# A change to a kernel

A Trainium2 kernel in raw Bass. Each change is traced through the code before it is run; then its result is given, and at the end why.

## The inputs

From the reference program:

~~~python
D_MODEL = 1024
BATCH = 1
SEQ = 512
DEPTH = 2
MLSTM_HEADS = 4
MLSTM_QK_DIM = 64
MLSTM_V_DIM = 128
MLSTM_QK_W = MLSTM_HEADS * MLSTM_QK_DIM
MLSTM_W = MLSTM_HEADS * MLSTM_V_DIM
MLSTM_CHUNK = 128
QK_CONV = 4
FORGET_BIAS = 3.0
ATTN_HEADS = 8
ATTN_KV_HEADS = 2
ATTN_HEAD_DIM = 64
ATTN_W = ATTN_HEADS * ATTN_HEAD_DIM
ATTN_KV_W = ATTN_KV_HEADS * ATTN_HEAD_DIM
WINDOW = 128
ROPE_THETA = 10000.0
MIX_W = MLSTM_W + ATTN_W
SPLITS = (MLSTM_QK_W, MLSTM_QK_W, MLSTM_W, MLSTM_W, 2 * MLSTM_HEADS, ATTN_W, ATTN_KV_W, ATTN_KV_W)
IN_W = sum(SPLITS)
D_FF = 2816
FFN_CONV = 3
EPS = 1e-6
GRID_W = 64
CTX_LEN = 256
D_MIX = D_MODEL
HEAD_DIM = 64
POOL_GROUPS = 4
POOL_WINDOWS = (2, 4, 8, 16)
POOL_DIM = D_MIX // 4
POOL_GROUP_DIM = POOL_DIM // POOL_GROUPS
NA_HEADS = (D_MIX - POOL_DIM) // 2 // HEAD_DIM
NA_DIM = NA_HEADS * HEAD_DIM
NA_KH = 8
NA_KW = 16
RET_HEADS = (D_MIX - POOL_DIM - NA_DIM) // HEAD_DIM
RET_DIM = RET_HEADS * HEAD_DIM
RET_CHUNK = 128
CONV_W = 3
def setup_inputs(seed=0):
    out = dict(first_inputs(seed))
    for name, value in second_inputs(seed + 1).items():
        if name != "x":
            out[name + "_2"] = value
    return out
def setup_inputs(seed=0):
    import zlib
    import numpy as np
    out = dict(_drawn_inputs(seed))
    spreads = {}
    factors = {'attn_sinks': 2.714,
     'b_mod_2': 3.808,
     'norm1_g_2': 8.0,
     'pool_scale_2': 8.0,
     'na_rpb_2': 31.717,
     'ret_decay_fwd_2': 3.651,
     'ret_decay_bwd_2': 3.618,
     'ret_gn_g_2': 8.0,
     'norm2_g_2': 8.0,
     'conv_b_2': 8.0,
     'final_g_2': 8.083}
    for name, (base, spread) in spreads.items():
        noise = np.random.default_rng([zlib.crc32(name.encode()), seed]).standard_normal(out[name].shape)
        drawn = base * np.exp(spread * noise) if base else spread * noise
        out[name] = __import__('jax').numpy.asarray(drawn.astype(out[name].dtype))
    for name, factor in factors.items():
        out[name] = (out[name] * factor).astype(out[name].dtype)
    return out
~~~

## The kernel

This version passes the check below. Parts that the changes do not touch are left out, as marked.

~~~python
from contextlib import ExitStack
import numpy as np
import concourse.bass as bass
from concourse import mybir
F32 = mybir.dt.float32
F32R = mybir.dt.float32r
ALU = mybir.AluOpType
ACT = mybir.ActivationFunctionType
AX = mybir.AxisListType
P = 128
D = 1024
DC = D // P
SEQ = 512
CTX = 256
TOK = SEQ + CTX
DEPTH = 2
EPS = 1e-6
FF = 2816
HALF = FF // P // 2
# ... lines 20 to 22 left out
NK, NV, RK, RV, PO, NQ, RQ, RG = 0, 3, 6, 9, 12, 14, 17, 20
# ... lines 24 to 26 left out
RET_H = 6
# ... lines 28 to 48 left out
        self.sem = ctx.enter_context(nc.semaphore(name))
        self.base = 0
        self.n = 0
    def at(self, n):
        return n + self.base
# ... lines 54 to 68 left out
def at(i, n=1):
    return slice(i, i + n) if isinstance(i, int) else bass.ds(i, n)
def build(nc, a, out):
    ctx = ExitStack()
    with ctx:
        base = (nc.sbuf_base + 31) // 32 * 32
        used = [base]
        def sb(name, shape, dt=F32, offset=None):
            size = 4 * int(np.prod(shape[1:]))
            if offset is None:
                offset = used[0]
                used[0] += (size + 31) // 32 * 32
            return nc.alloc_sbuf_tensor_at(name, shape, dt, offset=offset)
        def room(size):
            offset = used[0]
# ... lines 84 to 90 left out
        o_stage = used[0]
# ... lines 92 to 119 left out
        Z = sb("Z", [P, N2, TOK], offset=o_big)
# ... lines 121 to 126 left out
        PS = [ctx.enter_context(nc.psum_tensor(f"PS{i}", [P, 1024], F32)) for i in range(4)]
        sig = {}
        def S(name):
            if name not in sig:
                sig[name] = Signal(nc, ctx, name)
            return sig[name]
        def block():
            return nc.Block(no_gpsimd_drain=True)
        def done(**counts):
            for name, n in counts.items():
                S(name).base += n
                S(name).n = 0
        def load(pairs):
            loaded = S("small_loaded")
            with block() as b:
                @b.sync
                def _(sp):
                    for dst, src in pairs:
                        sp.dma_start(dst, src).then_inc(loaded.sem, 16)
                    sp.wait_ge(loaded.sem, loaded.at(16 * len(pairs)))
# ... lines 147 to 176 left out
        def split_high(act, g, s, size):
            act.wait_ge(loaded[s].sem, loaded[s].at((g - s) * 8 + 16))
            act.activation(WH[s][:, 0:size], STAGE[s][:, 0:size], ACT.Copy).then_inc(w_hi.sem, 1)
# ... lines 180 to 190 left out
        def stream_act(act, segments):
            for seg, g, after in place(segments):
# ... lines 193 to 203 left out
                def hidden(t, s, j):
# ... lines 205 to 213 left out
                    if s == 1:
# ... lines 215 to 217 left out
                        act.activation(seg.gh[:, at(j), 0:tokens].rearrange("p a t -> p (a t)"),
                                       CV[:, 0:tokens], ACT.Copy).then_inc(g_hi.sem, 1)
# ... lines 220 to 309 left out
        def normed_stream(segments, tokens, scale, shift, fresh=False, gain=None):
# ... lines 311 to 316 left out
            with block() as b:
                @b.sync
                def _(sp):
                    stream_sync(sp, segments)
# ... lines 321 to 351 left out
                def _(dve):
                    if gain:
                        dve.wait_ge(rstd_done.sem, rstd_done.at(1))
                        y_scaled = S("y_scaled")
                        for c in range(DC + 1):
# ... lines 357 to 360 left out
                            if c:
                                dve.wait_ge(y_scaled.sem, y_scaled.at(c))
                                dve.tensor_tensor(X[:, c - 1, 0:SEQ], X[:, c - 1, 0:SEQ], Y[:, c - 1, :],
                                                  ALU.add).then_inc(added.sem, 1)
# ... lines 365 to 392 left out
                def _(pe):
                    if fresh:
                        if gain:
                            pe.wait_ge(log_done.sem, log_done.at(1))
                        for c in range(DC):
                            pe.wait_ge(sq_done.sem, sq_done.at(c + 1))
                            for t0, tn in rs:
                                ins = pe.matmul(PS[2][:, t0:t0 + tn], MEAN[:], SQ[c % 2][:, t0:t0 + tn],
                                                start=(c == 0), stop=(c == DC - 1))
                            ins.then_inc(sq_summed.sem, 1)
                    sq_done.base += sq0
                    stream_pe(pe, segments)
                    sq_done.base -= sq0
# ... lines 406 to 410 left out
        def update_x(gain):
            y_scaled = S("y_scaled")
            with block() as b:
                @b.scalar
                def _(act):
                    rstd_act(act, 1, SEQ, 0)
                @b.vector
                def _(dve):
                    dve.wait_ge(rstd_done.sem, rstd_done.at(1))
                    for c in range(DC + 1):
                        if c < DC:
                            dve.scalar_tensor_tensor(out=Y[:, c, :], in0=Y[:, c, :], scalar=gain(c),
                                                     in1=RSTD[:, 0:SEQ], op0=ALU.mult,
                                                     op1=ALU.mult).then_inc(y_scaled.sem, 1)
                        if c:
                            dve.wait_ge(y_scaled.sem, y_scaled.at(c))
                            dve.tensor_tensor(X[:, c - 1, 0:SEQ], X[:, c - 1, 0:SEQ], Y[:, c - 1, :],
                                              ALU.add).then_inc(added.sem, 1)
            done(log_done=1, rstd_done=1, y_scaled=DC, added=DC)
        def split_stream(src, chunks, tokens, segments):
            first = segments[0]
            first.ready = (h_lo, 0)
            with block() as b:
                @b.sync
                def _(sp):
                    stream_sync(sp, segments)
                @b.scalar
                def _(act):
                    for c, z in enumerate(chunks):
                        act.activation(HH[:, c, 0:tokens], src[:, z, 0:tokens], ACT.Copy).then_inc(h_hi.sem, 1)
                        if c == 3:
                            split_high(act, 0, 0, first.size)
                    split_high(act, 1, 1, first.size)
                    stream_act(act, segments)
                @b.vector
                def _(dve):
                    for c, z in enumerate(chunks):
                        dve.wait_ge(h_hi.sem, h_hi.at(c + 1))
                        dve.tensor_tensor(HL[:, c, 0:tokens], src[:, z, 0:tokens],
                                          HH[:, c, 0:tokens].bitcast(F32), ALU.subtract).then_inc(h_lo.sem, 1)
                        if c == 3:
                            split_low(dve, 0, 0, first.size)
                    split_low(dve, 1, 1, first.size)
                    stream_dve(dve, segments)
                @b.tensor
                def _(pe):
                    stream_pe(pe, segments)
            done(**stream_counts(segments), h_hi=DC, h_lo=DC)
        def region(offset, size):
            at_, end = [offset], offset + size
            def take(name, shape):
                o = at_[0]
                at_[0] += (4 * int(np.prod(shape[1:])) + 31) // 32 * 32
                assert at_[0] <= end, (name, at_[0], end)
                return sb(name, shape, offset=o)
            return take
# ... lines 467 to 504 left out
        def mod_copy(act, g, ps):
# ... lines 506 to 508 left out
            act.activation(MROW[0:2, :], ps[0:2, 0:3 * P], ACT.Copy).then_inc(mod_copied.sem, 1)
# ... lines 510 to 524 left out
                def _(dve):
                    mod_add(dve, l, MLSTM_TILES.start, MOD_N, MOD_LATE).then_inc(mod_sum.sem, 1)
                    dve.wait_ge(mod_sum.sem, mod_sum.at(1))
                    for dst, scale, gain in ((A1S[l], 1, V2_N1), (A2S[l], 4, V2_N2)):
                        dve.scalar_tensor_tensor(
                            out=dst[:], in0=MOD[:, scale * DC:(scale + 1) * DC, :], scalar=1.0,
                            in1=VEC[:, gain:gain + DC].unsqueeze(2).broadcast_to([P, DC, 2]),
                            op0=ALU.add, op1=ALU.mult)
            done(mod_sum=1)
        def mix1_prepare(VEC, l):
            vt_ps, vt_free, rot_ps, rot_free = S("vt_ps"), S("vt_free"), S("rot_ps"), S("rot_free")
            own_done, conv_done = S("own_done"), S("conv_done")
            rope = [AQ1, AQ1 + 1, AQ1 + 2, AQ1 + 3, AK1]
            with block() as b:
                @b.sync
                def _(sp):
                    mod_sync(sp, l, PREPARE_TILES)
                @b.tensor
                def _(pe):
                    pe.matmul(PS[3][0:4, 0:SEQ], CST1[:, C1_SELF:C1_SELF + 4], Z1[:, GT1, :],
                              start=True, stop=True)
                    for i in range(4):
                        if later(i - 1):
                            pe.wait_ge(vt_free.sem, vt_free.at(i - 1))
# ... lines 549 to 551 left out
                        ins.then_inc(vt_ps.sem, 1)
                    for i in range(4):
                        ins = pe.transpose(PS[2][:, i * P:i * P + P], Z1[:, AV1, i * P:i * P + P], IDENT)
                    ins.then_inc(vt_ps.sem, 1)
                    mod_rows(pe, 0, MOD_EARLY)
                    for n, c in enumerate(rope):
# ... lines 558 to 560 left out
                        if later(n - 1):
                            pe.wait_ge(rot_free.sem, rot_free.at(n - 1))
                        pe.matmul(PS[n % 2 + 2][:, SEQ:2 * SEQ], CST1[:, C1_RP:C1_RP + P], Z1[:, c, :],
                                  start=True, stop=True).then_inc(rot_ps.sem, 1)
                @b.scalar
                def _(act):
                    for i in range(4):
                        act.wait_ge(vt_ps.sem, vt_ps.at(i + 1))
                        act.activation(VT[:, i, :], PS[i % 2][:, 0:SEQ], ACT.Copy).then_inc(vt_free.sem, 1)
# ... lines 570 to 573 left out
                    act.wait_ge(vt_ps.sem, vt_ps.at(5))
                    act.activation(AVT[:].rearrange("p a b -> p (a b)"), PS[2][:, 0:SEQ],
                                   ACT.Copy).then_inc(vt_free.sem, 1)
# ... lines 577 to 584 left out
                def _(dve):
                    conv_done, rot_step = S("conv_done"), S("rot_step")
                    for c in range(4):
                        dve.wait_ge(own_done.sem, own_done.at(c + 1))
                        for k in range(3):
                            d = 3 - k
                            dve.scalar_tensor_tensor(
                                out=QK[:, c, d:SEQ], in0=Z1[:, c, 0:SEQ - d],
                                scalar=VEC[:, V1_CW + c * 4 + k:V1_CW + c * 4 + k + 1],
                                in1=QK[:, c, d:SEQ], op0=ALU.mult, op1=ALU.add).then_inc(conv_done.sem, 1)
                            dve.wait_ge(conv_done.sem, conv_done.next())
                    for n, c in enumerate(rope):
                        dve.wait_ge(rot_ps.sem, rot_ps.at(n + 1))
                        dve.tensor_tensor(HT[:], PS[n % 2 + 2][:, SEQ:2 * SEQ],
                                          CST1[:, C1_SIN:C1_SIN + SEQ], ALU.mult).then_inc(rot_free.sem, 1)
                        dve.tensor_tensor(Z1[:, c, :], Z1[:, c, :], CST1[:, C1_COS:C1_COS + SEQ],
                                          ALU.mult).then_inc(rot_step.sem, 1)
                        dve.wait_ge(rot_step.sem, rot_step.next())
                        dve.wait_ge(rot_free.sem, rot_free.at(n + 1))
                        dve.tensor_tensor(Z1[:, c, :], Z1[:, c, :], HT[:], ALU.add).then_inc(rot_step.sem, 1)
                        dve.wait_ge(rot_step.sem, rot_step.next())
            done(vt_ps=5, vt_free=5, rot_ps=5, rot_free=5, own_done=4, conv_done=12, rot_step=10)
        def mix1_gates(VEC, l):
            abs_done, exp_done, ln_done, scans, gt_ps = (S("abs_done"), S("exp_done"), S("ln_done"),
                                                         S("scan_step"), S("gt_ps"))
            with block() as b:
                @b.vector
                def _(dve):
                    scan_step = S("scan_step")
                    dve.tensor_scalar(LI[0:4, :], Z1[0:4, GT1, :], VEC[0:4, V1_GI:V1_GI + 1], None, ALU.add)
                    dve.tensor_scalar(XF[0:4, :], PS[3][0:4, 0:SEQ], VEC[0:4, V1_GF:V1_GF + 1],
                                      None, ALU.add).then_inc(scan_step.sem, 1)
# ... lines 617 to 623 left out
                    dve.tensor_tensor_scan(CUM[0:4, :], ONE4[0:4, :], XF[0:4, :], 0.0,
                                           ALU.mult, ALU.add).then_inc(scan_step.sem, 1)
# ... lines 626 to 638 left out
                def _(sp):
                    mod_sync(sp, l, GATE_TILES)
                @b.scalar
                def _(act):
                    act.wait_ge(scans.sem, scans.at(1))
                    act.activation(AB[0:4, :], XF[0:4, :], ACT.Abs).then_inc(abs_done.sem, 1)
                    act.wait_ge(abs_done.sem, abs_done.at(1))
                    act.activation(AB[0:4, :], AB[0:4, :], ACT.Exp, scale=-1.0).then_inc(exp_done.sem, 1)
                    act.wait_ge(exp_done.sem, exp_done.at(1))
                    act.activation(AB[0:4, :], AB[0:4, :], ACT.Ln, bias=ONES[0:4, 0:1]).then_inc(ln_done.sem, 1)
                    for g in (2, 3, 4):
                        mod_copy(act, g, MOD_EARLY)
                @b.tensor
                def _(pe):
                    for g in (2, 3):
                        mod_turn(pe, g - 1, MOD_EARLY)
                        mod_rows(pe, g, MOD_EARLY)
                    pe.wait_ge(scans.sem, scans.at(5))
                    for i in range(4):
                        ins = pe.transpose(PS[3][:, SEQ + 4 * i:SEQ + 4 * i + 4],
                                           GG[0:4, i * P:i * P + P], IDENT[0:4, 0:4])
                    ins.then_inc(gt_ps.sem, 1)
                    mod_turn(pe, 3, MOD_EARLY)
                    mod_rows(pe, 4, MOD_EARLY)
                    mod_turn(pe, 4, MOD_EARLY)
            done(scan_step=7, abs_done=1, exp_done=1, ln_done=1, gt_ps=1)
        def mlstm(VEC, l):
            names = ("bc_ps", "em_done", "w_exp", "w_done", "s_ps", "p_done", "pv_done", "den_step",
                     "hsq_done", "hms_ps", "hln_done", "hrstd", "head_out")
            bc_ps, em_done, w_exp, w_done, s_ps, p_done, pv_done, den_step, hsq, hms, hln, hrstd, head_out = (
                S(n) for n in names)
            NB = SEQ // P
            N = 4 * NB
            with block() as b:
                @b.sync
                def _(sp):
                    mod_sync(sp, l, MLSTM_TILES)
                @b.tensor
                def _(pe):
                    def rows(h):
                        sel = CST1[0:4, C1_SELH + h * P:C1_SELH + (h + 1) * P]
                        if later(h):
                            pe.wait_ge(w_exp.sem, w_exp.at(NB * h))
# ... lines 682 to 685 left out
                    def scores(n):
# ... lines 687 to 690 left out
                        pe.matmul(PS[1][:, q:q + SEQ - i * P], QK[r:r + 64, 2 + h // 2, i * P:i * P + P],
                                  QK[r:r + 64, h // 2, i * P:SEQ], start=True, stop=True).then_inc(s_ps.sem, 1)
# ... lines 693 to 698 left out
                    for n in range(N):
# ... lines 700 to 712 left out
                        pe.matmul(PS[2][:, SEQ + i * P:], ONES[:], w,
                                  start=(i == 0), stop=(i == NB - 1)).then_inc(pv_done.sem, 1)
# ... lines 715 to 755 left out
                def _(pool):
                    for n in range(N):
                        pool.wait_ge(w_exp.sem, w_exp.at(n + 1))
                        pool.affine_select(out=WT[n % 2][:, 0:P], in_=WT[n % 2][:, 0:P],
                                           compare_op=ALU.is_ge, fill=0.0, base=0, pattern=[[1, P]],
                                           channel_multiplier=-1).then_inc(w_done.sem, 1)
                @b.vector
                def _(dve):
                    def weigh(h, i):
                        n, q = NB * h + i, (i % 2) * SEQ
                        dve.wait_ge(s_ps.sem, s_ps.at(n + 1))
# ... lines 767 to 772 left out
                    def divide(h):
                        dve.wait_ge(pv_done.sem, pv_done.at(NB * (h + 1)))
# ... lines 775 to 808 left out
        def window_attention(VEC, l):
            names = ("s_ps", "masked", "max_step", "exp_done", "sink_exp", "norm_step", "pt_ps",
                     "pt_done", "pv_done", "o_done")
            s_ps, masked, max_step, exp_done, sink_exp, norm_step, pt_ps, pt_done, pv_done, o_done = (
# ... lines 813 to 818 left out
            with block() as b:
                @b.sync
                def _(sp):
                    mod_sync(sp, l, WINDOW_TILES)
                @b.tensor
                def _(pe):
                    def scores(u):
# ... lines 826 to 835 left out
                        ins.then_inc(s_ps.sem, 1)
# ... lines 837 to 871 left out
                def _(act):
                    def turned(u):
# ... lines 874 to 877 left out
                        act.activation(PTT[u % 2][:, b0:], PS[2][:, b0:], ACT.Copy).then_inc(pt_done.sem, 1)
# ... lines 879 to 893 left out
                def _(dve):
                    max_step, norm_step = S("max_step"), S("norm_step")
                    def masked_max(u):
# ... lines 897 to 899 left out
                        dve.wait_ge(s_ps.sem, s_ps.at(u + 1))
# ... lines 901 to 903 left out
                        dve.scalar_tensor_tensor(
                            out=PW[u % 2][:, :, lo:],
                            in0=PS[u % 2][:].rearrange("p (j s) -> p j s", j=4)[:, :, lo:],
                            scalar=0.125, in1=mask, op0=ALU.mult, op1=ALU.add).then_inc(masked.sem, 1)
# ... lines 908 to 914 left out
                        dve.tensor_tensor(SE[u % 2], MXV[u % 2], sink, ALU.add).then_inc(max_step.sem, 1)
# ... lines 916 to 924 left out
                    for u, (n, kv) in enumerate(units):
# ... lines 926 to 930 left out
                        dve.tensor_tensor(SUMS[u % 2], SUMS[u % 2], SE[u % 2], ALU.add).then_inc(norm_step.sem, 1)
# ... lines 932 to 957 left out
        def pooling_and_gather(tokens, VEC, layer):
            vt_ps, vt_free, vg_done, small_loaded = S("vt_ps"), S("vt_free"), S("vg_done"), S("small_loaded")
# ... lines 960 to 962 left out
            with block() as b:
                @b.gpsimd
                def _(pool):
                    pool.memset(PP[0][:], 0.0).then_inc(pads.sem, 1)
                @b.sync
                def _(sp):
                    for dst, src in ((INV[:], a["const_pool"]), (PWM[:], a["pool_w"][layer]), (CNM[:], a["const_na"])):
                        sp.dma_start(dst, src).then_inc(small_loaded.sem, 16)
                    sp.wait_ge(small_loaded.sem, small_loaded.at(48))
                @b.scalar
                def _(act):
                    def gather(k):
                        if later(2 * k - 2):
                            act.wait_ge(vt_ps.sem, vt_ps.at(2 * k - 2))
# ... lines 977 to 985 left out
                    act.activation(ZERO[:], ZERO[:], ACT.Copy).then_inc(copied.sem, 1)
                    gather(1)
                    for g in range(10):
                        act.wait_ge(vt_ps.sem, vt_ps.at(g + 1))
                        act.activation(VTN[:, g, :], PS[g % 2][:, 0:3 * P], ACT.Copy).then_inc(vt_free.sem, 1)
                        if g % 2 and g // 2 + 2 < 4:
                            gather(g // 2 + 2)
                    for c in range(3):
                        for k in range(4):
                            act.activation(QP[:, c, k * P:k * P + P].rearrange("p (r g) -> p r g", r=8),
                                           grid(Z[:, NQ + c, 0:SEQ], (0, 8), 16 * k, 16), ACT.Copy, scale=0.125)
                    if tokens == TOK:
                        act.activation(QP[:, :, SEQ:TOK], Z[:, NQ:NQ + 3, SEQ:TOK], ACT.Copy, scale=0.125)
                    act.wait_ge(y_ps.sem, y_ps.at(2))
                    for c in range(2):
                        for t0, tn in rs:
                            act.activation(Z[:, PO + c, t0:t0 + tn], PS[2 + c][:, t0:t0 + tn], ACT.Copy,
                                           scale=VEC[:, V2_PS + c:V2_PS + c + 1])
                @b.vector
                def _(dve):
                    pool_step = S("pool_step")
                    dve.wait_ge(copied.sem, copied.at(1))
                    N = PADN
                    dve.tensor_tensor(PP[1][:, :, 1:N], PP[0][:, :, 0:N - 1], PP[0][:, :, 1:N], ALU.add).then_inc(pool_step.sem, 1)
                    dve.wait_ge(pool_step.sem, pool_step.next())
                    for i, d in ((2, 1), (3, 2), (4, 4)):
                        dve.tensor_tensor(PP[i][:, :, 2 * d:N - 2 * d + 1], PP[i - 1][:, :, d:N - 3 * d + 1],
                                          PP[i - 1][:, :, 3 * d:N - d + 1], ALU.add).then_inc(pool_step.sem, 1)
# ... lines 1014 to 1024 left out
                    for c in range(2):
                        dve.tensor_tensor(PU[:, c, 0:tokens], PU[:, c, 0:tokens],
                                          Z[:, PO + c, 0:tokens], ALU.subtract).then_inc(pool_step.sem, 1)
                        dve.wait_ge(pool_step.sem, pool_step.next())
                @b.tensor
                def _(pe):
                    for g in range(10):
                        if later(g - 1):
                            pe.wait_ge(vt_free.sem, vt_free.at(g - 1))
                        pe.wait_ge(vg_done.sem, vg_done.at(min(g // 2 + 1, 4)))
                        for c in range(3):
                            if g < 8:
                                src = SQ[g // 2 % 2][:, c * PAIR + (g % 2) * P:c * PAIR + (g % 2) * P + P]
                            else:
                                src = Z[:, NV + c, SEQ + (g - 8) * P:SEQ + (g - 7) * P]
                            ins = pe.transpose(PS[g % 2][:, c * P:c * P + P], src, IDENT)
                        ins.then_inc(vt_ps.sem, 1)
# ... lines 1042 to 1048 left out
            done(pads=1, copied=1, pool_step=4 + 4 * len(rs) + 2, y_ps=2, vt_ps=10, vt_free=10, vg_done=4,
                 small_loaded=48)
        h3 = region(o_h, 2 * DC * TOK * 4)
# ... lines 1052 to 1055 left out
        def neighborhood(bias, layer, tokens):
# ... lines 1057 to 1059 left out
            names = ("s_ps", "masked", "max_step", "exp_done", "norm_step", "pt_ps", "pt_done",
                     "pv_done", "o_done", "bias_done")
            s_ps, masked, max_step, exp_done, norm_step, pt_ps, pt_done, pv_done, o_done, bias_done = (
                S(n) for n in names)
            bias_in = [S("bias_in0"), S("bias_in1")]
# ... lines 1065 to 1069 left out
            with block() as b:
                @b.sync
                def _(sp):
                    small_loaded = S("small_loaded")
                    for h in range(NA_H):
                        if h == 2:
                            sp.dma_start(CR[:], a["const_ret"]).then_inc(small_loaded.sem, 16)
                        if later(4 * (h - 1)):
                            sp.wait_ge(masked.sem, masked.at(4 * (h - 1)))
                        sp.dma_start(BM[h % 2][:], bias[layer * NA_H + h]).then_inc(bias_in[h % 2].sem, 16)
                    sp.wait_ge(small_loaded.sem, small_loaded.at(16))
                @b.gpsimd
                def _(pool):
                    for h in range(NA_H):
                        pool.wait_ge(bias_in[h % 2].sem, bias_in[h % 2].at(16 * (h // 2 + 1)))
                        pool.tensor_tensor(BM[h % 2][:], BM[h % 2][:], CNM[:], ALU.add).then_inc(bias_done.sem, 1)
                @b.tensor
                def _(pe):
                    def scores(u):
# ... lines 1089 to 1092 left out
                        if local(k):
                            q = QP[r:r + 64, h // 2, k * P:k * P + P]
                            pe.matmul(score_bank(u)[:, 0:PAIR].rearrange("p (a b) -> p a b", b=SPAN), q,
                                      grid(Z[r:r + 64, NK + h // 2, 0:SEQ], (0, 8), COL0[k], SPAN),
# ... lines 1097 to 1099 left out
                        pe.matmul(score_bank(u)[:, PAIR:SEQ], q, Z[r:r + 64, NK + h // 2, SEQ:TOK],
                                  start=True, stop=True).then_inc(s_ps.sem, 1)
# ... lines 1102 to 1116 left out
                    for u, (h, k) in enumerate(units):
# ... lines 1118 to 1130 left out
                def _(act):
                    def turned(u):
# ... lines 1133 to 1136 left out
                        act.activation(PTN[u % 2][:, lo:], PS[2][:, o + lo:o + SEQ], ACT.Copy).then_inc(pt_done.sem, 1)
                    for u, (h, k) in enumerate(units):
# ... lines 1139 to 1148 left out
                def _(dve):
                    norm_step = S("norm_step")
                    def masked_max(u):
                        h, k = units[u]
                        lo = 0 if local(k) else PAIR
                        dve.wait_ge(s_ps.sem, s_ps.at(u + 1))
                        if local(k):
                            dve.wait_ge(bias_done.sem, bias_done.at(h + 1))
                            dve.tensor_tensor(score_bank(u)[:, 0:PAIR], score_bank(u)[:, 0:PAIR],
                                              BM[h % 2][:, k * PAIR:k * PAIR + PAIR],
                                              ALU.add).then_inc(masked.sem, 1)
# ... lines 1160 to 1164 left out
                    def store_rows(u):
# ... lines 1166 to 1169 left out
                        if local(k):
                            dst = grid(Z[r:r + 64, NQ + h // 2, 0:SEQ], (0, 8), 16 * k, 16)
                            src = PS[3][r:r + 64, o:o + P].rearrange("p (r c) -> p r c", c=16)
                        else:
                            dst = Z[r:r + 64, NQ + h // 2, SEQ + (k - 4) * P:SEQ + (k - 3) * P]
                            src = PS[3][r:r + 64, o:o + P]
                        dve.tensor_copy(dst, src).then_inc(o_done.sem, 1)
                    masked_max(0)
                    for u, (h, k) in enumerate(units):
# ... lines 1179 to 1182 left out
                        dve.reciprocal(SUMS[u % 2], SUMS[u % 2]).then_inc(norm_step.sem, 1)
                        dve.wait_ge(norm_step.sem, norm_step.next())
                        dve.tensor_scalar(PN[u % 2][:, lo:], PN[u % 2][:, lo:], SUMS[u % 2], None, ALU.mult).then_inc(norm_step.sem, 1)
                        dve.wait_ge(norm_step.sem, norm_step.next())
                        if u > 1:
                            store_rows(u - 2)
                    store_rows(U - 2)
                    store_rows(U - 1)
            done(s_ps=U, masked=24, max_step=U, exp_done=U, norm_step=2 * U, pt_ps=U, pt_done=U,
                 pv_done=U, o_done=U, bias_done=NA_H, bias_in0=48, bias_in1=48, small_loaded=16)
# ... lines 1193 to 1206 stand in the diff
            rot_ps, rot_free, vt_ps, vt_free = S("rot_ps"), S("rot_free"), S("vt_ps"), S("vt_free")
# ... lines 1208 to 1213 stand in the diff
                        if later(n - 1):
                            pe.wait_ge(rot_free.sem, rot_free.at(n - 1))
                        pe.matmul(PS[n % 2 + 2][:, 0:SEQ], RROT, Z[:, c, 0:SEQ],
                                  start=True, stop=True).then_inc(rot_ps.sem, 1)
                    for g, (_, chunk, t0) in enumerate(jobs):
                        if later(g - 1):
                            pe.wait_ge(vt_free.sem, vt_free.at(g - 1))
                        for c in range(3):
                            ins = pe.transpose(PS[g % 2][:, c * P:c * P + P], Z[:, chunk + c, t0:t0 + P], IDENT)
                        ins.then_inc(vt_ps.sem, 1)
                @b.scalar
                def _(act):
# ... lines 1226 to 1231 stand in the diff
                    for n, c in enumerate(rope):
                        dve.wait_ge(rot_ps.sem, rot_ps.at(n + 1))
                        dve.tensor_tensor(ROT[:], PS[n % 2 + 2][:, 0:SEQ], CR[:, CR_SIN:CR_SIN + SEQ],
                                          ALU.mult).then_inc(rot_free.sem, 1)
                        dve.tensor_tensor(Z[:, c, 0:SEQ], Z[:, c, 0:SEQ], CR[:, CR_COS:CR_COS + SEQ],
# ... lines 1237 to 1245 stand in the diff
            decay_exp, decay_step, st_ps, s_ps, p_done, pv_done, y_done = (S(n) for n in names)
            DSTEPS = 3 + 4 + 2 + 2
            N = RET_H * per
            with block() as b:
                @b.scalar
                def _(act):
                    for h in range(RET_H):
                        lf, lb = VEC[:, V2_LF + h:V2_LF + h + 1], VEC[:, V2_LB + h:V2_LB + h + 1]
                        strip, qd, kdec = STRIP[h % 2], QD[h % 2], KDEC[h % 2]
                        if h:
                            act.wait_ge(decay_step.sem, decay_step.at(DSTEPS * (h - 1) + 3))
                        if h > 1:
                            act.wait_ge(p_done.sem, p_done.at(per * (h - 1)))
                            act.wait_ge(y_done.sem, y_done.at(h - 1))
                        act.activation(strip[:, 3 * P:], CR[:, CR_DP:CR_DP + SEQ], ACT.Exp, scale=lf)
                        act.activation(strip[:, 0:3 * P], CR[:, CR_DN:CR_DN + 3 * P], ACT.Exp, scale=lb)
                        act.activation(BACK[:], CR[:, CR_DN + 3 * P:CR_DN + SEQ], ACT.Exp, scale=lb)
                        act.activation(qd[:, 0, :], CR[:, CR_QF:CR_QF + SEQ], ACT.Exp, scale=lf)
                        act.activation(qd[:, 1, :], CR[:, CR_QB:CR_QB + SEQ], ACT.Exp, scale=lb)
                        act.activation(kdec[:, 0:2], CR[:, CR_KE:CR_KE + 2], ACT.Exp, scale=lf)
                        act.activation(kdec[:, 2:4], CR[:, CR_KE + 2:CR_KE + 4], ACT.Exp,
                                       scale=lb).then_inc(decay_exp.sem, 1)
# ... lines 1268 to 1294 stand in the diff
                            pe.wait_ge(decay_step.sem, decay_step.at(DSTEPS * (h + 1)))
# ... lines 1296 to 1313 stand in the diff
                        dve.tensor_tensor(mid, mid, CR[:, CR_MF:CR_MF + P], ALU.mult).then_inc(decay_step.sem, 1)
                        dve.tensor_tensor(BACK[:], BACK[:], CR[:, CR_MB:CR_MB + P],
                                          ALU.mult).then_inc(decay_step.sem, 1)
                        dve.wait_ge(decay_step.sem, decay_step.at(DSTEPS * h + 2))
# ... lines 1318 to 1334 stand in the diff
                    keep_states(0)
                    for n in range(N):
                        h, i = divmod(n, per)
                        r, c = 64 * (h % 2), h // 2
                        dve.wait_ge(decay_step.sem, decay_step.at(DSTEPS * h + 3))
                        dve.wait_ge(s_ps.sem, s_ps.at(n + 1))
                        if later(n - 1):
                            dve.wait_ge(pv_done.sem, pv_done.at(n - 1))
                        tn, kb = (SEQ, i) if i < NB else (CTX, i - NB)
                        dve.scalar_tensor_tensor(out=PR[n % 2][:, 0:tn], in0=PS[n % 2][:, 0:tn], scalar=0.125,
                                                 in1=STRIP[h % 2][:, (3 - kb) * P:(3 - kb) * P + tn],
                                                 op0=ALU.mult, op1=ALU.mult).then_inc(p_done.sem, 1)
                        if i == 1 and h + 1 < RET_H:
                            decays(h + 1)
                        if i == 3 and h + 1 < RET_H:
                            keep_states(h + 1)
# ... lines 1351 to 1359 stand in the diff
                S("mean_ps"), S("centred"), S("sq_done"), S("var_ps"), S("log_done"), S("rstd_done"), S("out_step"))
            rs = ranges(tokens)
            R = [SQ[0], SQ[1], RSTD]
            with block() as b:
                @b.tensor
                def _(pe):
                    for c in range(3):
                        for t0, tn in rs:
                            ins = pe.matmul(PS[c][:, t0:t0 + tn], BLK, Z[:, RQ + c, t0:t0 + tn], start=True, stop=True)
                        ins.then_inc(mean_ps.sem, 1)
                    for c in range(3):
                        pe.wait_ge(sq_done.sem, sq_done.at(c + 1))
                        for t0, tn in rs:
                            ins = pe.matmul(PS[c][:, t0:t0 + tn], BLK, R[c][:, t0:t0 + tn], start=True, stop=True)
                        ins.then_inc(var_ps.sem, 1)
                @b.scalar
                def _(act):
                    act.activation(Z[:, RG:RG + 3, 0:tokens], Z[:, RG:RG + 3, 0:tokens], ACT.Silu)
                    for c in range(3):
                        act.wait_ge(centred.sem, centred.at(c + 1))
                        act.activation(R[c][:, 0:tokens], Z[:, RQ + c, 0:tokens], ACT.Square).then_inc(sq_done.sem, 1)
                    for c in range(3):
                        act.wait_ge(var_ps.sem, var_ps.at(c + 1))
                        act.activation(R[c][:, 0:tokens], PS[c][:, 0:tokens], ACT.Ln,
                                       bias=EPSC[:, 0:1]).then_inc(ln_done.sem, 1)
                    for c in range(3):
                        act.wait_ge(ln_done.sem, ln_done.at(c + 1))
                        act.activation(R[c][:, 0:tokens], R[c][:, 0:tokens], ACT.Exp, scale=-0.5).then_inc(rstd.sem, 1)
                @b.vector
                def _(dve):
                    out_step = S("out_step")
                    for c in range(3):
                        dve.wait_ge(mean_ps.sem, mean_ps.at(c + 1))
                        dve.tensor_tensor(Z[:, RQ + c, 0:tokens], Z[:, RQ + c, 0:tokens], PS[c][:, 0:tokens],
                                          ALU.subtract).then_inc(centred.sem, 1)
                    for c in range(3):
                        dve.wait_ge(rstd.sem, rstd.at(c + 1))
                        dve.scalar_tensor_tensor(out=Z[:, RQ + c, 0:tokens], in0=Z[:, RQ + c, 0:tokens],
# ... lines 1398 to 1400 left out
                        dve.tensor_tensor(Z[:, RG + c, 0:tokens], Z[:, RG + c, 0:tokens],
                                          Z[:, RQ + c, 0:tokens], ALU.mult).then_inc(out_step.sem, 1)
                        dve.wait_ge(out_step.sem, out_step.next())
            done(mean_ps=3, centred=3, sq_done=3, var_ps=3, log_done=3, rstd_done=3, out_step=6)
        with block() as b:
            @b.gpsimd
            def _(pool):
                filled = S("filled")
                pool.memset(ONES[:], 1.0).then_inc(filled.sem, 1)
                pool.wait_ge(filled.sem, filled.next())
                pool.memset(MEAN[:], 1.0 / D).then_inc(filled.sem, 1)
                pool.wait_ge(filled.sem, filled.next())
                pool.memset(EPSC[:], EPS).then_inc(filled.sem, 1)
                pool.wait_ge(filled.sem, filled.next())
                pool.memset(ZERO[:], 0.0).then_inc(filled.sem, 1)
                pool.wait_ge(filled.sem, filled.next())
        load([(CS[:], a["consts"]), (CST1[:], a["const1"]), (X[:, :, 0:SEQ], a["x"]), (X[:, :, SEQ:TOK], a["ctx"]),
# ... lines 1418 to 1421 left out
            def _(act):
                act.activation(SC[:], CC[:], ACT.Silu)
        def zero(c, st):
            return ZERO[:, 0:1]
        def store(z, tokens, first=0):
            def put(act, t, acc):
                return act.activation(z[:, at(t + first), 0:tokens].rearrange("p a t -> p (a t)"),
                                      acc[:, 0:tokens], ACT.Copy)
# ... lines 1430 to 1434 left out
        def add_y(dve, t, acc):
            return dve.tensor_tensor(chunk(Y, t, SEQ), chunk(Y, t, SEQ), acc[:, 0:SEQ], ALU.add)
        def column(vec, first):
            return lambda c, st=0: vec[:, first + c:first + c + 1]
        for l in range(DEPTH):
# ... lines 1440 to 1452 left out
            for half in range(2):
                segments += [
                    Segment(a["w_up"], (2 * l + half) * 2 * HALF, 2 * HALF, DC, HH, HL, SEQ, kind="hidden",
                            half=half, gh=GH1, gl=GL1, own=2, others=((1, 1), (0, 2)), vec=VEC,
                            tap_col=V1_FCW, bias_col=None),
                    Segment(a["w_down"], (2 * l + half) * DC, DC, HALF, GH1, GL1, SEQ,
                            ready=(g_lo, half * HALF), out_dve=add_y if half else to_y,
                            squares=(lambda t: chunk(Y, t, SEQ)) if half else None)]
            normed_stream(segments, SEQ, column(VEC, V1_PREF), zero, gain=column(VEC, V1_POST))
        for l in range(DEPTH):
            VEC, MOD, A1, A2 = VEC2[l], MODS[l], A1S[l], A2S[l]
            tokens = TOK if l < DEPTH - 1 else SEQ
            def mod(which):
                return lambda c, st: MOD[:, at(c + which * DC), st]
            def gated_by(which):
                def put(dve, t, acc):
                    for st, (t0, tn) in enumerate(ranges(tokens)):
                        x = X[:, at(t), t0:t0 + tn].rearrange("p a t -> p (a t)")
                        ins = dve.scalar_tensor_tensor(out=x, in0=acc[:, t0:t0 + tn], scalar=mod(which)(t, st),
                                                       in1=x, op0=ALU.mult, op1=ALU.add)
# ... lines 1473 to 1476 left out
            normed_stream([Segment(a["w_in2"], l * N2, N2_KV, DC, HH, HL, TOK, out_act=store(Z, TOK)),
                           Segment(a["w_in2"], l * N2 + N2_KV, N2 - N2_KV, DC, HH, HL, tokens,
                                   out_act=store(Z, tokens, N2_KV))],
                          TOK, lambda c, st: A1[:, c, st:st + 1], mod(0), fresh=(l == 0))
# ... lines 1481 to 1484 left out
            split_stream(Z, [PO, PO + 1, NQ, NQ + 1, NQ + 2, RG, RG + 1, RG + 2], tokens,
                         [Segment(a["w_out2"], l * DC, DC, DC, HH, HL, tokens, out_dve=gated_by(2), squares=x_rows)])
            segments = []
            for half in range(2):
                segments += [
                    Segment(a["w_up2"], (2 * l + half) * 2 * HALF, 2 * HALF, DC, HH, HL, tokens, kind="hidden",
                            half=half, gh=GH, gl=GL, own=1, others=((0, 1), (2, -1)), vec=VEC,
                            tap_col=V2_CW, bias_col=V2_CB),
                    Segment(a["w_down2"], (2 * l + half) * DC, DC, HALF, GH, GL, tokens,
                            ready=(g_lo, half * HALF), out_dve=gated_by(5), squares=x_rows if half else None)]
            normed_stream(segments, tokens, lambda c, st: A2[:, c, st:st + 1], mod(3))
        fin, out_stored = S("fin"), S("out_stored")
        with block() as b:
            @b.scalar
            def _(act):
                rstd_act(act, 1, SEQ, 0)
            @b.vector
            def _(dve):
                dve.wait_ge(rstd_done.sem, rstd_done.at(1))
                for c in range(DC):
                    dve.scalar_tensor_tensor(out=X[:, c, 0:SEQ], in0=X[:, c, 0:SEQ], scalar=FIN[:, c:c + 1],
                                             in1=RSTD[:, 0:SEQ], op0=ALU.mult, op1=ALU.mult).then_inc(fin.sem, 1)
            @b.sync
            def _(sp):
                for c in range(DC):
                    sp.wait_ge(fin.sem, fin.at(c + 1))
                    sp.dma_start(out[:, c, :], X[:, c, 0:SEQ]).then_inc(out_stored.sem, 16)
                sp.wait_ge(out_stored.sem, 16 * DC)
def constants():
# ... lines 1514 to 1540 left out
    pool = np.zeros((P, 2, TOK), f)
    for g, w in enumerate((2, 4, 8, 16)):
        rows = slice(64 * (g % 2), 64 * (g % 2) + 64)
        for t0, n in ((0, SEQ), (SEQ, CTX)):
# ... lines 1545 to 1670 left out
~~~

## The check

Each version is built for the chip and then run in the instruction-level simulator with its race detector on. The run must end, and the outputs must be finite and agree with the reference within bounds. A version can fail by a data race, a semaphore race, a deadlock, NaN or inf, wrong values, a read of memory that it has not written, or a refusal by the build. The simulator fills memory that was never written with NaN and refuses most reads of bytes that still belong to an earlier tile.

## Change 1, to the kernel above

~~~diff
--- before.py
+++ after.py
@@ -1193,14 +1193,16 @@
         h4 = region(o_h, 16 * P * 8)
         VR = h4("VR", [P, 6, 3 * P])
         KR = h4("KR", [P, 2, 3 * P])
-        KD = [h4(f"KD{i}", [P, 4, 64]) for i in range(2)]
-        ST = [h4(f"ST{i}", [P, 2, 64]) for i in range(2)]
         after_cr = 16 * P * 8 + (4 * CR_N + 31) // 32 * 32
         h5 = region(o_h + after_cr, 2 * DC * TOK * 4 - after_cr)
         STRIP = [h5(f"STRIP{i}", [P, 7 * P]) for i in range(2)]
         BACK = h5("BACK", [P, P])
         QD = [h5(f"QD{i}", [P, 2, SEQ]) for i in range(2)]
-        PR = [sb(f"PR{i}", [P, SEQ], offset=o_stage + i * SEQ * 4) for i in range(2)]
+        st2 = region(o_stage, 6 * HALF * P * 4)
+        PR = [st2(f"PR{i}", [P, SEQ]) for i in range(2)]
+        QZ = st2("QZ", [P, RET_H, TOK])
+        KD = [st2(f"KD{i}", [P, 4, P]) for i in range(2)]
+        ST = [st2(f"ST{i}", [P, 2, P]) for i in range(2)]
         ROT = sb("ROT", [P, SEQ], offset=o_tmp)
         KDEC = [SM[:, 80:84], SM[:, 84:88]]
         def retention(tokens, VEC):
@@ -1208,6 +1210,17 @@
             rope = [RQ, RQ + 1, RQ + 2, RK, RK + 1, RK + 2]
             jobs = [(VR[:, g, :], RV, g * P) for g in range(6)] + [(KR[:, g, :], RK, SEQ + g * P) for g in range(2)]
             with block() as b:
+                @b.gpsimd
+                def _(pool):
+                    zeroed = S("zeroed")
+                    for i, r in enumerate((0, 64)):
+                        other = slice(64 - r, 128 - r)
+                        pool.memset(QZ[other, i::2, 0:tokens], 0.0).then_inc(zeroed.sem, 1)
+                        pool.wait_ge(zeroed.sem, zeroed.at(3 * i + 1))
+                        pool.memset(KD[i][:], 0.0).then_inc(zeroed.sem, 1)
+                        pool.wait_ge(zeroed.sem, zeroed.at(3 * i + 2))
+                        pool.memset(ST[i][:], 0.0).then_inc(zeroed.sem, 1)
+                        pool.wait_ge(zeroed.sem, zeroed.at(3 * i + 3))
                 @b.tensor
                 def _(pe):
                     for n, c in enumerate(rope):
@@ -1226,6 +1239,10 @@
                     for g, (dst, _, _) in enumerate(jobs):
                         act.wait_ge(vt_ps.sem, vt_ps.at(g + 1))
                         act.activation(dst, PS[g % 2][:, 0:3 * P], ACT.Copy).then_inc(vt_free.sem, 1)
+                    if tokens == TOK:
+                        for h in range(RET_H):
+                            r, c = 64 * (h % 2), h // 2
+                            act.activation(QZ[r:r + 64, h, SEQ:TOK], Z[r:r + 64, RQ + c, SEQ:TOK], ACT.Copy)
                 @b.vector
                 def _(dve):
                     rot_step = S("rot_step")
@@ -1237,9 +1254,15 @@
                                           ALU.mult).then_inc(rot_step.sem, 1)
                         dve.wait_ge(rot_step.sem, rot_step.next())
                         dve.wait_ge(rot_free.sem, rot_free.at(n + 1))
-                        dve.tensor_tensor(Z[:, c, 0:SEQ], Z[:, c, 0:SEQ], ROT[:], ALU.add).then_inc(rot_step.sem, 1)
+                        if n < 3:
+                            dve.tensor_tensor(QZ[0:64, 2 * n, 0:SEQ], Z[0:64, c, 0:SEQ], ROT[0:64, :], ALU.add)
+                            dve.tensor_tensor(QZ[64:128, 2 * n + 1, 0:SEQ], Z[64:128, c, 0:SEQ], ROT[64:128, :],
+                                              ALU.add).then_inc(rot_step.sem, 1)
+                        else:
+                            dve.tensor_tensor(Z[:, c, 0:SEQ], Z[:, c, 0:SEQ], ROT[:],
+                                              ALU.add).then_inc(rot_step.sem, 1)
                         dve.wait_ge(rot_step.sem, rot_step.next())
-            done(rot_ps=6, rot_free=6, vt_ps=8, vt_free=8, rot_step=12)
+            done(rot_ps=6, rot_free=6, vt_ps=8, vt_free=8, rot_step=12, zeroed=6)
             NB = SEQ // P
             per = NB + (2 if tokens == TOK else 0)
             names = ("decay_exp", "decay_step", "st_ps", "s_ps", "p_done", "pv_done", "y_done")
@@ -1268,27 +1291,26 @@
                 @b.tensor
                 def _(pe):
                     def states(h):
-                        r = 64 * (h % 2)
                         pe.wait_ge(decay_step.sem, decay_step.at(DSTEPS * h + 9))
                         for d in range(2):
                             for g in range(2):
-                                ins = pe.matmul(PS[3][r:r + 64, SEQ + 64 * d:SEQ + 64 * d + 64],
+                                ins = pe.matmul(PS[3][:, SEQ + 64 * d:SEQ + 64 * d + 64],
                                                 KD[h % 2][:, 2 * d + g, :], VR[:, NB + g, h * 64:h * 64 + 64],
                                                 start=(g == 0), stop=(g == 1))
                         ins.then_inc(st_ps.sem, 1)
                     def scores(n):
                         h, i = divmod(n, per)
-                        r, c = 64 * (h % 2), h // 2
+                        c = h // 2
                         if later(n - 1):
                             pe.wait_ge(p_done.sem, p_done.at(n - 1))
                         t0, tn, kb = (0, SEQ, i) if i < NB else (SEQ, CTX, i - NB)
-                        pe.matmul(PS[n % 2][:, 0:tn], Z[r:r + 64, RK + c, t0 + kb * P:t0 + kb * P + P],
-                                  Z[r:r + 64, RQ + c, t0:t0 + tn], start=True, stop=True).then_inc(s_ps.sem, 1)
+                        pe.matmul(PS[n % 2][:, 0:tn], Z[:, RK + c, t0 + kb * P:t0 + kb * P + P],
+                                  QZ[:, h, t0:t0 + tn], start=True, stop=True).then_inc(s_ps.sem, 1)
                     states(0)
                     scores(0)
                     for n in range(N):
                         h, i = divmod(n, per)
-                        r = 64 * (h % 2)
+                        y_x = PS[2][:, h % 2 * SEQ:h % 2 * SEQ + SEQ]
                         if n + 1 < N:
                             scores(n + 1)
                         if i == 0:
@@ -1296,18 +1318,17 @@
                             if later(h - 1):
                                 pe.wait_ge(y_done.sem, y_done.at(h - 1))
                             for d in range(2):
-                                pe.matmul(PS[2][r:r + 64, 0:SEQ], ST[h % 2][r:r + 64, d, :],
-                                          QD[h % 2][r:r + 64, d, :], start=(d == 0), stop=False)
+                                pe.matmul(y_x, ST[h % 2][:, d, :], QD[h % 2][:, d, :], start=(d == 0), stop=False)
                         pe.wait_ge(p_done.sem, p_done.at(n + 1))
-                        dst, tn = (PS[2][r:r + 64, 0:SEQ], SEQ) if i < NB else (PS[2][r:r + 64, SEQ:SEQ + CTX], CTX)
-                        pe.matmul(dst, VR[:, i, h * 64:h * 64 + 64], PR[n % 2][:, 0:tn],
+                        dst, tn = (y_x, SEQ) if i < NB else (PS[3][:, h % 2 * CTX:h % 2 * CTX + CTX], CTX)
+                        pe.matmul(dst, VR[:, i, h // 2 * P:h // 2 * P + P], PR[n % 2][:, 0:tn],
                                   start=(i == NB), stop=(i == NB - 1 or i == per - 1)).then_inc(pv_done.sem, 1)
                         if i == 2 and h + 1 < RET_H:
                             states(h + 1)
                 @b.vector
                 def _(dve):
                     def decays(h):
-                        r, c = 64 * (h % 2), h // 2
+                        r = 64 * (h % 2)
                         strip, qd, kd = STRIP[h % 2], QD[h % 2], KD[h % 2]
                         mid = strip[:, 3 * P:4 * P]
                         dve.wait_ge(decay_exp.sem, decay_exp.at(h + 1))
@@ -1318,17 +1339,17 @@
                         dve.tensor_tensor(mid, mid, BACK[:], ALU.add).then_inc(decay_step.sem, 1)
                         for d in range(2):
                             for g in range(2):
-                                dve.tensor_scalar(kd[:, 2 * d + g, :], KR[:, g, h * 64:h * 64 + 64],
+                                dve.tensor_scalar(kd[:, 2 * d + g, r:r + 64], KR[:, g, h * 64:h * 64 + 64],
                                                   KDEC[h % 2][:, 2 * d + g:2 * d + g + 1], 0.125,
                                                   ALU.mult, ALU.mult).then_inc(decay_step.sem, 1)
                         for d in range(2):
-                            dve.tensor_tensor(qd[r:r + 64, d, :], qd[r:r + 64, d, :], Z[r:r + 64, RQ + c, 0:SEQ],
+                            dve.tensor_tensor(qd[r:r + 64, d, :], qd[r:r + 64, d, :], QZ[r:r + 64, h, 0:SEQ],
                                               ALU.mult).then_inc(decay_step.sem, 1)
                     def keep_states(h):
                         r = 64 * (h % 2)
                         dve.wait_ge(st_ps.sem, st_ps.at(h + 1))
                         for d in range(2):
-                            dve.tensor_copy(ST[h % 2][r:r + 64, d, :],
+                            dve.tensor_copy(ST[h % 2][r:r + 64, d, r:r + 64],
                                             PS[3][r:r + 64, SEQ + 64 * d:SEQ + 64 * d + 64]
                                             ).then_inc(decay_step.sem, 1)
                     decays(0)
@@ -1351,9 +1372,10 @@
                         if i == per - 1:
                             dve.wait_ge(pv_done.sem, pv_done.at(per * (h + 1)))
                             if tokens == TOK:
-                                dve.tensor_copy(Z[r:r + 64, RQ + c, SEQ:TOK], PS[2][r:r + 64, SEQ:SEQ + CTX])
+                                dve.tensor_copy(Z[r:r + 64, RQ + c, SEQ:TOK],
+                                                PS[3][r:r + 64, h % 2 * CTX:h % 2 * CTX + CTX])
                             dve.tensor_copy(Z[r:r + 64, RQ + c, 0:SEQ],
-                                            PS[2][r:r + 64, 0:SEQ]).then_inc(y_done.sem, 1)
+                                            PS[2][r:r + 64, h % 2 * SEQ:h % 2 * SEQ + SEQ]).then_inc(y_done.sem, 1)
             U = per * RET_H
             done(decay_exp=RET_H, decay_step=DSTEPS * RET_H, st_ps=RET_H, s_ps=U, p_done=U, pv_done=U, y_done=RET_H)
             mean_ps, centred, sq_done, var_ps, ln_done, rstd, out_step = (
~~~

### Trace

1. Hunks in order.
 - Layout: `KD`, `ST` leave `h4`; `PR`, `QZ`, `KD`, `ST` go in `st2` at `o_stage`, with KD and ST widened to 128 columns.
 - First block: new gpsimd memsets with semaphore `zeroed`; ACT copies of context q into `QZ`; for n < 3 the rotated q goes to `QZ`; `done(..., zeroed=6)`.
 - PE: `states` writes all partitions of PS[3] columns 512 to 639; `scores` contracts 128 rows; `y_x` is a half of PS[2] chosen by h % 2; context output moves to PS[3] columns 0 to 511.
 - DVE: `decays` writes `kd` columns r to r+63 and reads `QZ`; `keep_states` writes a diagonal block of ST; the y copies read the new places.

2. Space. HALF = 2816/128/2 = 11, so the region holds 6·11·128·4 = 33792 bytes. PR takes 4096, QZ 6·768·4 = 18432, KD 2·2048 = 4096, ST 2·1024 = 2048. The sum is 28672, so `assert at_[0] <= end` holds with 5120 bytes over. `h4` now holds 9216 + 3072 = 12288 of 16384. `h5` is untouched. The lines that size the stage area are left out. In the printed code STAGE is used by the streaming blocks, which are separate from retention.

3. Who fills QZ? Pass i=0 has r=0 and `other` = 64:128, zeroing heads 0, 2, 4 in the upper rows. Pass i=1 zeroes rows 0:64 of heads 1, 3, 5. DVE at n=0 writes QZ[0:64, 0] and QZ[64:128, 1]; at n=2 heads 4 and 5. ACT writes rows r:r+64 at columns 512:768 when tokens is 768. Every half is covered, and the three engines' areas differ in partition or column, so no order between them is needed. In layer 1 tokens is 512, and only columns 0:512 are written and read.

4. Does the block close before the memsets end? `block()` passes `no_gpsimd_drain=True`, so the pool's own waits matter. Counts run 1, 2, 3 for i=0 and 4, 5, 6 for i=1; the last line waits `zeroed.at(6)`, after the last memset. `done` raises the base by 6, matching, and no other engine touches this semaphore.

5. The rotation. `dve.tensor_tensor(QZ[0:64, 2 * n, ...])` has no increment; the next op increments `rot_step`. The count per trip stays 2, total 12. Could ROT be overwritten at n+1 while the first op still reads it? The Trainium skill's PSUM page describes VectorE's queue as strict FIFO, and the second op, issued behind the first over an equally long row, carries the awaited increment, as do the grouped Exp activations ending in `decay_exp`. Both inputs and the output of each op start at partition 0 or both at 64, so no quadrants mix. Z's RQ chunk keeps only q·cos, so its later readers matter: `scores` and `decays` now use QZ, and the y copy overwrites Z. None reads the stale value.

6. Scores. Head 3: c=1, K is Z[:, RK+1, ...], all 128 rows, against QZ[:, 3], whose rows 0:64 are zero. Head 2's K rows meet zeros and are finite. The product equals the old one. Output is one bank of PS[n % 2], columns 0:512 or 0:256, as before.

7. States. KD[i] serves heads of parity i and always writes the same columns r:r+64, so the memset zeros survive. Output rows r:r+64 hold the state, other rows zero. Is bank 1 of PS[3] free, now that all quadrants are written? states(h) waits decay_step 11h + 9. The nine steps of decays(h) follow the two of keep_states(h-1) on DVE, so the read of the same bank is finished. For h=1: 20 = 11 + 9. The two d groups run one after another, so the second start clears bits only of a finished group.

8. Carried part. ST[h % 2] is nonzero only at rows r and columns r. QD's other rows hold exponentials written by ACT on all partitions and meet zero rows. Could they be inf times zero? The exponents use the same per-head scale and constant columns; their fill is left out, but nothing printed makes them differ by partition. PE waits decay_step 11(h+1), which covers keep_states(h) and, through DVE's wait on `decay_exp`, ACT's writes. ST reuse: keep_states(h+1) runs at i=3 of head h, after DVE waited pv_done per·h at the end of head h-1, past the matmuls that read that ST.

9. y bank. Head 0 uses bank 0 of PS[2], head 1 bank 1, head 2 bank 0 after y_done.at(1), which is head 0's copy. While DVE reads head h's bank, PE writes the other. The carried matmul starts the bank's bits and PV for i=0..3 accumulates; no other group opens there. With VR columns h//2·128 on, the 128 output rows hold both heads of the pair, and the copy takes only r:r+64, the right head.

10. Context in PS[3] bank 0. Heads h and h+1 use different columns but the same bank and now the same quadrants. Can PE's head h+1 write collide with DVE's copy of head h? The write at n = 6(h+1)+4 follows wait p_done.at(n+1). DVE issues that product after the head h copies at trip 6h+5, and those copies precede y_done on the same engine. For h=0: the PE write at n=10 needs p_done 11, while the copies come between products 6 and 7. Several later awaited DVE steps separate them. Start at i=4 clears bits of head h's finished columns, not data. The other DVE read, keep_states, uses bank 1 while context uses bank 0. Within a head, both context products finish before pv_done per·(h+1).

11. Deadlock and counts. states(h+1) is issued at i=2 of head h and waits decays(h+1), which DVE runs at i=1; keep_states(h+1) at i=3 waits that result. Order and increments are unchanged: 3+4+2+2 = 11. For layer 1 per=4, i=3 both keeps states and stores y; pv_done 4(h+1) needs p_done already given.

12. Reuse of QD and KD. ACT for h > 1 waits y_done.at(h-1), so head h-2's QD readers are done. decays(h+1) rewrites KD after keep_states(h-1) saw st_ps of states(h-1).

13. Legality. GpSimd touches only SBUF; matmuls have at most 128 columns by 512 within one bank; DVE copies start at partitions 0 or 64. Names `r` and `c` removed in PE and `decays` are not read there any more. The stepped slice `i::2` is an ordinary free-dim step of 2·768 elements.

14. Weighing. The riskiest access is the shared PS[3] bank 0, closed by `pe.wait_ge(p_done.sem, p_done.at(n + 1))`. The remaining doubt is the unprinted extent of the stage area. No fault follows from the printed lines, so the forecast is a pass.

Verdict before the run: it passes the check (chance of passing: 88 in 100).

### Result

The version passed the check. It also gave the right result on a Trainium2 chip.

## Why change 1 passed

A near version failed with a data race:

~~~text
RaceCondition: Serialization hazard (Pool instruction with Q7 core 0 writing SBUF partitions 64-79 then Pool instruction with Q7 core 4 writing SBUF partitions 64-79): the earlier instruction is Pool instruction #50 and engine Pool is only synchronized with Pool instructions through #49 when the current instruction issues; two Q7 cores both reading, or both writing, the same 16 SBUF partitions at the same time can corrupt data and hang the Pool engine (seen on trn2 hardware). Make the Pool engine wait for the earlier instruction's completion before it issues the current one.
Earlier instruction:
[cut]
~~~

From that version to this one:

~~~diff
--- before.py
+++ after.py
@@ -1213,10 +1213,13 @@
                 @b.gpsimd
                 def _(pool):
-                    for r in (0, 64):
+                    zeroed = S("zeroed")
+                    for i, r in enumerate((0, 64)):
                         other = slice(64 - r, 128 - r)
-                        pool.memset(QZ[other, r // 64::2, 0:tokens], 0.0)
-                        pool.memset(KD[r // 64][:, :, other], 0.0)
-                        pool.memset(ST[r // 64][other, :, :], 0.0)
-                        pool.memset(ST[r // 64][r:r + 64, :, other], 0.0)
+                        pool.memset(QZ[other, i::2, 0:tokens], 0.0).then_inc(zeroed.sem, 1)
+                        pool.wait_ge(zeroed.sem, zeroed.at(3 * i + 1))
+                        pool.memset(KD[i][:], 0.0).then_inc(zeroed.sem, 1)
+                        pool.wait_ge(zeroed.sem, zeroed.at(3 * i + 2))
+                        pool.memset(ST[i][:], 0.0).then_inc(zeroed.sem, 1)
+                        pool.wait_ge(zeroed.sem, zeroed.at(3 * i + 3))
                 @b.tensor
                 def _(pe):
@@ -1260,5 +1263,5 @@
                                               ALU.add).then_inc(rot_step.sem, 1)
                         dve.wait_ge(rot_step.sem, rot_step.next())
-            done(rot_ps=6, rot_free=6, vt_ps=8, vt_free=8, rot_step=12)
+            done(rot_ps=6, rot_free=6, vt_ps=8, vt_free=8, rot_step=12, zeroed=6)
             NB = SEQ // P
             per = NB + (2 if tokens == TOK else 0)
~~~

The easiest break is among the new Pool memsets. In the near version, `pool.memset(QZ[other, r // 64::2, 0:tokens], 0.0)` with r = 0 starts at partition 64, so Q7 core 0 writes partitions 64-79. The next line, `pool.memset(KD[r // 64][:, :, other], 0.0)`, starts at partition 0, so core 4 writes 64-79. The message names exactly these cores and partitions. It prints only #50, so this is the likely pair.

The two tiles hold different bytes, but that does not help: the message's rule concerns two cores on the same 16 partitions at the same time. The Trainium skill's GPSIMD Engine Reference adds that a core may start the next Pool instruction while others still work.

The passing version gives each memset `.then_inc(zeroed.sem, 1)`. Between that pair it has `pool.wait_ge(zeroed.sem, zeroed.at(3 * i + 1))`. Where the second pass begins, the first pass's `ST[0][:]`, which starts at 0, is followed by `QZ[0:64, ...]`, also at 0, after the wait for 3. The counts run 1 to 6, and `zeroed=6` in `done` carries the base to layer 1. `KD[i][:]` and `ST[i][:]` zero whole tiles, so the blocks off the diagonal stay zero.

On PSUM, `pe.wait_ge(p_done.sem, p_done.at(n + 1))` keeps PE off bank 0 of `PS[3]` until the copies of the previous head have ended.

The trace in hindsight. The forecast was right, but the real risk was closed for another reason. Step 4 recounted the `zeroed` waits 1 to 6 correctly, yet tied them only to the end of the block. It did not ask which Q7 core serves partitions 64-79 when one memset starts at 64 and the next at 0. Step 14 then named `PS[3]` bank 0 as the riskiest access. Steps 7 to 12 carry the PSUM and reuse case, and their counts hold: 20 = 11 + 9, and `p_done` 11 at n = 10. Steps 2, 8 and 14 left the stage area's extent and the fill of the decay constants open. The result settles both for these inputs.

To carry over. When memsets are added to the Pool queue, compare the start partitions of neighbouring ones: if they differ and the ranges overlap, different Q7 cores meet on the same 16 partitions even in different tiles. Check that Pool waits for each one's completion before it issues the next.
